# A change to a kernel

A Trainium2 kernel in Tile. Each change is traced through the code before it is run; then its result is given, and at the end why.

## The inputs

From the reference program:

~~~python
D_MODEL = 1024
BATCH = 1
SEQ = 256
DEPTH = 2
MLA_HEADS = 8
MLA_NOPE_DIM = 64
MLA_ROPE_DIM = 32
MLA_V_DIM = 64
MLA_Q_RANK = 384
MLA_KV_RANK = 256
MLA_QK_DIM = MLA_NOPE_DIM + MLA_ROPE_DIM
MOBA_HEADS = 8
MOBA_HEAD_DIM = 64
MOBA_WIDTH = MOBA_HEADS * MOBA_HEAD_DIM
MOBA_BLOCK = 256
MOBA_TOPK = 3
MOBA_Q_CHUNK = 16
CONV_CH = 512
CONV_WIDTH = 31
D_FF = 2816
FFN_CONV_WIDTH = 3
ATTN_Q_BLOCK = 128
ROPE_THETA = 10000.0
NORM_EPS = 1e-6
N_BRANCH = 3
D_IN = MLA_Q_RANK + MLA_KV_RANK + MLA_ROPE_DIM + 3 * MOBA_WIDTH + 2 * CONV_CH + N_BRANCH * D_MODEL
kernel_name = 'hybrid_mla_moba_conformer_convffn_adaln'
~~~

The reference program's inputs, by name, type and shape:

~~~text
x: float32 [1, 256, 1024]
c: float32 [1, 1024]
positions: int32 [1, 256]
w_mod: float32 [2, 1024, 6144]
b_mod: float32 [2, 6144]
mix_norm_g: float32 [2, 1024]
w_in: float32 [2, 1024, 6304]
mla_q_norm_g: float32 [2, 384]
w_uq: float32 [2, 384, 768]
mla_kv_norm_g: float32 [2, 256]
w_ukv: float32 [2, 256, 1024]
mla_qn_nope_g: float32 [2, 64]
mla_qn_rope_g: float32 [2, 32]
mla_kn_nope_g: float32 [2, 64]
mla_kn_rope_g: float32 [2, 32]
w_mla_o: float32 [2, 512, 1024]
moba_qn_g: float32 [2, 64]
moba_kn_g: float32 [2, 64]
w_moba_o: float32 [2, 512, 1024]
conv_dw_w: float32 [2, 31, 512]
conv_dw_b: float32 [2, 512]
conv_ln_g: float32 [2, 512]
conv_ln_b: float32 [2, 512]
w_conv_pw2: float32 [2, 512, 1024]
b_conv_pw2: float32 [2, 1024]
w_out: float32 [2, 1024, 1024]
ffn_norm_g: float32 [2, 1024]
w_up: float32 [2, 1024, 5632]
ffn_dw_w: float32 [2, 3, 5632]
ffn_dw_b: float32 [2, 5632]
w_down: float32 [2, 2816, 1024]
~~~

## The kernel

This version passes the check below. Parts that the changes do not touch are left out, as marked.

~~~python
import math
from contextlib import ExitStack
import concourse.bass as bass
import concourse.tile as tile
from concourse import mybir
from concourse._compat import with_exitstack
from concourse.masks import make_causal_mask, make_identity
F32 = mybir.dt.float32
F32R = mybir.dt.float32r
BF16 = mybir.dt.bfloat16
I32 = mybir.dt.int32
AF = mybir.ActivationFunctionType
ALU = mybir.AluOpType
AX = mybir.AxisListType
P = 128
S = 256
NB = 2
D = 1024
KD = 8
L = 2
H = 8
NF = 22
EPS = 1e-6
MASKED = -1e30
MAGIC = 12582912.0
COLS = {}
# ... lines 27 to 34 left out
NCOL = _o
def _two_pi_parts():
    parts, rest = [], 2.0 * math.pi
    for _ in range(4):
        e = math.floor(math.log2(rest))
        q = 2.0 ** (e - 11)
        p = math.floor(rest / q) * q
        parts.append(p)
        rest -= p
    return parts
@with_exitstack
def trunk_kernel(ctx, tc, xT, crow, ccol, pos, invf, modb_d, cols_d, grow_d, wm0, wm, win1, wv,
                 wci, wgc, wgab, wuq, wukv, wo3, wout, wup, wdn, out):
    nc = tc.nc
    te, ac, ve, gp, sy = nc.tensor, nc.scalar, nc.vector, nc.gpsimd, nc.sync
    cst = ctx.enter_context(tc.tile_pool(name="cst", bufs=1))
    per = ctx.enter_context(tc.tile_pool(name="per", bufs=1))
    wk = ctx.enter_context(tc.tile_pool(name="wk", bufs=2))
    psp = ctx.enter_context(tc.tile_pool(name="psp", bufs=4, space=bass.MemoryType.PSUM))
    uid = [0]
    def nm(s):
        uid[0] += 1
        return f"{s}_{uid[0]}"
    def psa():
        return psp.tile([P, 512], F32, tag="psa", name=nm("psa"), bufs=5)
    def psb():
        return psp.tile([P, 512], F32, tag="psb", name=nm("psb"), bufs=3)
    def e1():
        return wk.tile([P, S], F32, tag="e1", name=nm("e1"), bufs=6)
    def mq(n=D):
        return wk.tile([P, n], F32, tag="mq", name=nm("mq"), bufs=4)
    def ma(n=768):
        return wk.tile([P, n], F32, tag="ma", name=nm("ma"), bufs=4)
    def b2():
        return wk.tile([P, 512], F32, tag="b2", name=nm("b2"), bufs=3)
    def small(n, tag="sm", bufs=12):
        return wk.tile([P, n], F32, tag=tag, name=nm(tag), bufs=bufs)
    def wload(src, n):
        t = wk.tile([P, 2048], F32, tag="raw", name=nm("raw"), bufs=3)
        sy.dma_start(t[:, :n], src)
        return t
    hi_tags = [("whi", 4)]
    lo_tags = [("wlo", 3)]
    turn = [0]
    def split(raw):
        n = raw.shape[1]
        turn[0] += 1
        th, nh = hi_tags[turn[0] % len(hi_tags)]
        tl, nl = lo_tags[turn[0] % len(lo_tags)]
        hi = wk.tile([P, 1024], F32R, tag=th, name=nm("whi"), bufs=nh)
        lo = wk.tile([P, 1024], F32R, tag=tl, name=nm("wlo"), bufs=nl)
        ac.activation(hi[:, :n], raw, AF.Copy)
        ve.tensor_tensor(lo[:, :n], raw, hi[:, :n].bitcast(F32), op=ALU.subtract)
        return hi, lo
    def split2(raw, n, c):
        per_piece = max(1, 1024 // c)
        res = []
        for k0 in range(0, n, per_piece):
            kn = min(per_piece, n - k0)
            hi, lo = split(raw[:, k0 * c:(k0 + kn) * c])
            for k in range(kn):
                res.append((hi[:, k * c:(k + 1) * c], lo[:, k * c:(k + 1) * c]))
        return res
    def mm3(o, a, b, start, stop):
        te.matmul(o, a[0], b[0], start=start, stop=False)
        te.matmul(o, a[0], b[1], start=False, stop=False)
        te.matmul(o, a[1], b[0], start=False, stop=stop)
    ident = cst.tile([P, P], F32, name="ident")
    make_identity(nc, ident)
    identb = cst.tile([P, P], BF16, name="identb")
    make_identity(nc, identb)
    maskb = cst.tile([P, P], BF16, name="maskb")
    make_causal_mask(nc, maskb, MASKED)
    ones = cst.tile([P, 1], F32, name="ones")
    ve.memset(ones, 1.0)
    mean_w = cst.tile([P, P], F32, name="mean_w")
    ve.memset(mean_w, 1.0 / 512.0)
    mhalf = cst.tile([P, 24], F32, name="mhalf")
    ve.memset(mhalf, -0.5)
    x = per.tile([P, KD, S], F32, name="x")
# ... lines 115 to 118 left out
    cc = per.tile([P, KD], F32, name="cc")
    sy.dma_start(cc, ccol)
    modb = per.tile([P, L, 48], F32, name="modb")
    sy.dma_start(modb, modb_d)
    col, grow = {}, {}
    def load_cols(l):
        t = wk.tile([P, NCOL], F32, tag="col", name=nm("col"), bufs=1)
        sy.dma_start(t, cols_d[l])
        col[l] = t
        t = wk.tile([P, 192], F32, tag="grow", name=nm("grow"), bufs=1)
        sy.dma_start(t, grow_d[l])
        grow[l] = t
    load_cols(0)
    posi = per.tile([P, NB], I32, name="posi")
    sy.dma_start(posi, pos)
    invt = per.tile([P, 48], F32, name="invt")
    sy.dma_start(invt, invf)
    def cv(l, name):
        a, b = COLS[name]
        return col[l][:, a:b]
    def silu_inplace(dst, src, n, th):
        ac.activation(th, src, AF.Tanh, scale=0.5)
        ve.scalar_tensor_tensor(dst, th, 1.0, src, op0=ALU.add, op1=ALU.mult)
        ve.tensor_scalar(dst, dst, 0.5, None, op0=ALU.mult)
    cact = per.tile([P, KD], F32, name="cact")
# ... lines 144 to 147 left out
    mod = [per.tile([P, 48], F32, name=f"mod{l}") for l in range(L)]
    def mod_first(k):
        raw = wload(wm0[k], 2048)
        acc = small(2, "m0", 4)
        for i in range(2):
            junk = mq()
            ve.scalar_tensor_tensor(junk, raw[:, i * D:(i + 1) * D], 1.0, ca_row,
                                    op0=ALU.mult, op1=ALU.mult, accum_out=acc[:, i:i + 1])
            ve.tensor_tensor(mod[0][:, i * 8 + k:i * 8 + k + 1], acc[:, i:i + 1],
                             modb[:, 0, i * 8 + k:i * 8 + k + 1], op=ALU.add)
# ... lines 158 to 169 left out
        pt = psa()
# ... lines 171 to 177 left out
    def mod_rounds(*rounds):
        for l, r in rounds:
            yield from mod_round(l, r)
    def step(gen, n=1):
        for _ in range(n):
            next(gen, None)
    posf = per.tile([P, NB], F32, name="posf")
    ve.tensor_copy(posf, posi)
    trig = per.tile([P, 2, 96], F32, name="trig")
    def make_trig():
        ang = e1()[:, 0:192]
        for i in range(2):
            for b in range(NB):
                ve.tensor_scalar(ang[:, i * 96 + b * 48:i * 96 + b * 48 + 48], invt, posf[:, b:b + 1], None,
                                 op0=ALU.mult)
        kk = e1()[:, 0:192]
        kh = e1()[:, 0:192]
        for i in range(2):
            ve.tensor_scalar(kk[:, i * 96:i * 96 + 96], ang[:, i * 96:i * 96 + 96], 1.0 / (2.0 * math.pi),
                             0.25 * i, op0=ALU.mult, op1=ALU.add)
        ve.tensor_scalar(kk, kk, MAGIC, None, op0=ALU.add)
        ve.tensor_scalar(kk, kk, -MAGIC, None, op0=ALU.add)
        ve.tensor_scalar(kh, kk, 1.0 / 2048.0, None, op0=ALU.mult)
        ve.tensor_scalar(kh, kh, MAGIC, None, op0=ALU.add)
        ve.tensor_scalar(kh, kh, -MAGIC, None, op0=ALU.add)
        ve.tensor_scalar(kh, kh, 2048.0, None, op0=ALU.mult)
        ve.tensor_tensor(kk, kk, kh, op=ALU.subtract)
        c1, c2, c3, c4 = _two_pi_parts()
        for kt, c in ((kh, c1), (kk, c1), (kh, c2), (kk, c2), (kh, c3), (kk, c3), (kh, c4)):
            ve.scalar_tensor_tensor(ang, kt, -c, ang, op0=ALU.mult, op1=ALU.add)
        ve.tensor_scalar(ang[:, 96:192], ang[:, 96:192], math.pi / 2.0, None, op0=ALU.add)
        ve.tensor_scalar(ang, ang, 3.1415925, -3.1415925, op0=ALU.min, op1=ALU.max)
        ac.activation(trig.rearrange("p a b -> p (a b)"), ang, AF.Sin)
    cs2a = per.tile([P, 2, NB, 32], F32, name="cs2a")
    cs2b = per.tile([P, 2, NB, 64], F32, name="cs2b")
    def make_bases():
        tv = trig.rearrange("p i (b f) -> p i b f", b=NB)
        for dst, lo, w in ((cs2a, 0, 16), (cs2b, 16, 32)):
            sn = tv[:, 0, :, lo:lo + w]
            cs = tv[:, 1, :, lo:lo + w]
            ve.tensor_copy(dst[:, 0, :, 0:w], cs)
            ve.tensor_copy(dst[:, 0, :, w:2 * w], cs)
            ve.tensor_copy(dst[:, 1, :, 0:w], sn)
            ve.tensor_scalar(dst[:, 1, :, w:2 * w], sn, -1.0, None, op0=ALU.mult)
    def make_tables(l):
        ta = wk.tile([P, 2, NB, 2, 32], F32, tag="ta", name=nm("ta"), bufs=1)
        tb = wk.tile([P, 2, NB, 2, 64], F32, tag="tb", name=nm("tb"), bufs=1)
        for t, base, g, w in ((ta, cs2a, grow[l][:, 0:64], 32), (tb, cs2b, grow[l][:, 64:192], 64)):
            for i in range(2):
                for qk in range(2):
                    ve.tensor_tensor(t[:, i, :, qk, :], base[:, i, :, :],
                                     g[:, qk * w:(qk + 1) * w].unsqueeze(1).to_broadcast([P, NB, w]),
                                     op=ALU.mult)
        return ta, tb
    def rstd_of(ssum, n, scale):
        r = small(n, "rs", 8)
        ve.tensor_scalar(r, ssum, scale, EPS, op0=ALU.mult, op1=ALU.add)
        gp.tensor_tensor(r, r, mhalf[:, :n], op=ALU.pow)
        return r
    def sq_sums(srcs):
        st = psb()
        n = len(srcs)
        for k, src in enumerate(srcs):
            sq = e1()
            ac.activation(sq, src, AF.Square)
            for b in range(NB):
                te.matmul(st[:, b:b + 1], sq[:, b * P:(b + 1) * P], ones,
                          start=(k == 0 and b == 0), stop=(k == n - 1 and b == 1))
        return st[:, 0:NB]
    def bcast_rows(r):
        bc = psb()
        for b in range(NB):
            te.matmul(bc[:, b * P:(b + 1) * P], r[:, b:b + 1].to_broadcast([P, P]), ident,
                      start=True, stop=True)
        return bc[:, 0:S]
    def norm_stats():
        return bcast_rows(rstd_of(sq_sums([x[:, k, :] for k in range(KD)]), NB, 1.0 / D))
    def norm_tile(k, bc, gs, sh, hh, hl):
        t = e1()
        ve.scalar_tensor_tensor(t, x[:, k, :], gs, bc, op0=ALU.mult, op1=ALU.mult)
        ac.activation(hh[:, k, :], t, AF.Identity, bias=sh)
        ve.scalar_tensor_tensor(hl[:, k, :], t, sh, hh[:, k, :].bitcast(F32), op0=ALU.add, op1=ALU.subtract)
    def mod_gain(l, part, gname, lo=0, hi=8):
        t = small(hi - lo, "gs", 12)
        ve.scalar_tensor_tensor(t, mod[l][:, part * 8 + lo:part * 8 + hi], 1.0, cv(l, gname)[:, lo:hi],
                                op0=ALU.add, op1=ALU.mult)
        return t
    def new_h():
        hh = wk.tile([P, KD, S], F32R, tag="hh", name=nm("hh"), bufs=1)
        hl = wk.tile([P, KD, S], F32R, tag="hl", name=nm("hl"), bufs=1)
        return hh, hl
    def rope(dst1, dst2, a, b, w):
        ve.tensor_tensor(dst1, a[..., 0:w], b[..., w:2 * w], op=ALU.add)
        ve.tensor_tensor(dst2, a[..., w:2 * w], b[..., 0:w], op=ALU.add)
    def attn4(qT, kT, kdim, v, vd, scale, scq, oth, otl, oslot):
# ... lines 273 to 297 left out
        slots = []
        for h in range(4):
            pr = wk.tile([P, 384], F32, tag="p", name=nm("p"), bufs=3)
# ... lines 301 to 306 left out
            while len(slots) >= 4:
# ... lines 308 to 311 left out
                pt = wk.tile([P, 512], F32, tag="pT", name=nm("pT"), bufs=3)
# ... lines 313 to 334 left out
    def layer(l):
# ... lines 336 to 339 left out
        if l == 0:
            bcs = e1()
            ve.tensor_copy(bcs, bc)
            bc = bcs
        hh, hl = new_h()
        if l == 1:
            gs1 = mod_gain(l, 1, "mix_g")
        pq = [psb() for _ in range(2)]
        pkv = psb()
        pqk = [[psa() for _ in range(2)] for _ in range(2)]
        for k in range(KD):
# ... lines 351 to 357 left out
            w1 = split(raw[:, 0:672])
            w2 = split(raw[:, 672:1696])
            st, sp = (k == 0), (k == KD - 1)
            for b in range(NB):
                a = (hh[:, k, b * P:(b + 1) * P], hl[:, k, b * P:(b + 1) * P])
                mm3(pq[b][:, 0:416], a, [w[:, 0:416] for w in w1], st, sp)
                mm3(pkv[:, b * S:(b + 1) * S], a, [w[:, 416:672] for w in w1], st and b == 0, sp and b == 1)
                for i in range(2):
                    mm3(pqk[b][i], a, [w[:, i * 512:(i + 1) * 512] for w in w2], st, sp)
# ... lines 367 to 370 left out
        mods = mod_rounds((0, 1), (0, 2)) if l == 0 else mod_rounds((1, 2))
        qlh = wk.tile([P, 4, S], F32R, tag="lh0", name=nm("qlh"), bufs=1)
        qll = wk.tile([P, 4, S], F32R, tag="lh1", name=nm("qll"), bufs=1)
        klt = wk.tile([P, 4, S], F32R, tag="lh2", name=nm("klt"), bufs=1)
        klh, kll = klt[:, 0:2, :], klt[:, 2:4, :]
        lats = []
        lrs = []
        krs = []
        for b in range(NB):
            lat = ma(640)
            ac.activation(lat[:, 0:384], pq[b][:, 0:384], AF.Copy)
            ac.activation(lat[:, 384:640], pkv[:, b * S:(b + 1) * S], AF.Copy)
            kr = small(128, "kr", 2)
            ac.activation(kr[:, 96:128], pq[b][:, 384:416], AF.Copy)
            krs.append(kr)
            lss = small(3, "lss", 2)
            jk = b2()
            for i, (src, n) in enumerate(((lat[:, 0:384], 384), (lat[:, 384:640], 256), (kr[:, 96:128], 32))):
                ac.activation(jk[:, 0:n], src, AF.Square, scale=n ** -0.5, accum_out=lss[:, i:i + 1])
            lrs.append(rstd_of(lss, 3, 1.0))
            lats.append(lat)
        for g0, n, gname, dh, dl, off in ((0, 3, "q_g", qlh, qll, 0), (0, 2, "kv_g", klh, kll, 384)):
            for c in range(n):
                pt = psb()
                for b in range(NB):
                    te.transpose(pt[:, b * P:(b + 1) * P], lats[b][:, off + c * P:off + (c + 1) * P], ident)
                gcol = cv(l, gname)[:, c:c + 1]
                ac.activation(dh[:, c, :], pt[:, 0:S], AF.Identity, scale=gcol)
                ve.scalar_tensor_tensor(dl[:, c, :], pt[:, 0:S], gcol, dh[:, c, :].bitcast(F32),
                                        op0=ALU.mult, op1=ALU.subtract)
        qks = []
        for b in range(NB):
            t = mq()
            for i in range(2):
                ac.activation(t[:, i * 512:(i + 1) * 512], pqk[b][i], AF.Copy)
            qks.append(t)
        pv = [psb() for _ in range(2)]
        for u in range(2):
            raw = wload(wv[l, u], 2048)
            for kk, w in enumerate(split2(raw, 4, 512)):
                k = 4 * u + kk
                for b in range(NB):
                    mm3(pv[b], (hh[:, k, b * P:(b + 1) * P], hl[:, k, b * P:(b + 1) * P]), w, k == 0, k == KD - 1)
        vb = wk.tile([P, NB, 512], F32, tag="vb", name=nm("vb"), bufs=1)
        for b in range(NB):
            ac.activation(vb[:, b, :], pv[b], AF.Copy)
        qa = []
        kvs = []
        wq = split2(wload(wuq[l, :, 0:1536], 1536), 2, 768) + split2(wload(wuq[l, :, 1536:2304], 768), 1, 768)
        for b in range(NB):
            t = ma()
            for i in range(2):
                pp = psb()
                for k in range(3):
                    mm3(pp[:, 0:384], (qlh[:, k, b * P:(b + 1) * P], qll[:, k, b * P:(b + 1) * P]),
                        [w[:, i * 384:(i + 1) * 384] for w in wq[k]], k == 0, k == 2)
                ac.activation(t[:, i * 384:(i + 1) * 384], pp[:, 0:384], AF.Copy, scale=lrs[b][:, 0:1])
            qa.append(t)
        wkv = split2(wload(wukv[l], 2048), 2, 1024)
        for b in range(NB):
            t = wk.tile([P, H, P], F32, tag="kv", name=nm("kv"), bufs=2)
            tf = t.rearrange("p h c -> p (h c)")
            for i in range(2):
                pp = psb()
                for k in range(2):
                    mm3(pp, (klh[:, k, b * P:(b + 1) * P], kll[:, k, b * P:(b + 1) * P]),
                        [w[:, i * 512:(i + 1) * 512] for w in wkv[k]], k == 0, k == 1)
                ac.activation(tf[:, i * 512:(i + 1) * 512], pp, AF.Copy, scale=lrs[b][:, 1:2])
            kvs.append(t)
        qTb = wk.tile([P, 4, S], F32, tag="qkT", name=nm("qTb"), bufs=3)
        kTb = wk.tile([P, 4, S], F32, tag="qkT", name=nm("kTb"), bufs=3)
        scb = []
        for b in range(NB):
            sq = mq()
            ac.activation(sq, qks[b], AF.Square)
            ss = small(16, "ss", 2)
            ve.tensor_reduce(ss, sq.rearrange("p (g d) -> p g d", d=64), axis=AX.X, op=ALU.add)
            rr = rstd_of(ss, 16, 1.0 / 64.0)
            sc = small(8, "scb", 4)
            ve.tensor_scalar(sc, rr[:, 0:8], 64 ** -0.5, None, op0=ALU.mult)
            scb.append(sc)
            ra = qks[b]
            rb = mq()
            for t, i in ((rb, 1), (ra, 0)):
                for qk in range(2):
                    ve.tensor_tensor(t[:, qk * 512:(qk + 1) * 512].rearrange("p (h d) -> p h d", h=H),
# ... lines 457 to 463 left out
            for i, dst in ((0, qTb), (1, kTb)):
                pt = psa()
                for c in range(4):
                    te.transpose(pt[:, c * P:(c + 1) * P], ra[:, i * 512 + c * P:i * 512 + (c + 1) * P], ident)
                ac.activation(dst[:, :, b * P:(b + 1) * P], pt.rearrange("p (c t) -> p c t", c=4), AF.Copy)
        oah = wk.tile([P, 4, S], F32R, tag="oah", name=nm("oah"), bufs=1)
        oal = wk.tile([P, 4, S], F32R, tag="oal", name=nm("oal"), bufs=1)
        obh = wk.tile([P, 4, S], F32R, tag="obh", name=nm("obh"), bufs=1)
        obl = wk.tile([P, 4, S], F32R, tag="obl", name=nm("obl"), bufs=1)
        for g in range(2):
            attn4(lambda h: qTb[64 * g:64 * g + 64, h, :], lambda h: kTb[64 * g:64 * g + 64, h, :], 64,
                  lambda h, kb: vb[:, kb, (2 * h + g) * 64:(2 * h + g + 1) * 64], 64, None,
                  [scb[b][:, g::2] for b in range(NB)], obh, obl, 2 * g)
        gk = small(1, "gk", 2)
        ve.memset(gk, 1.0)
        ve.tensor_tensor(gk[0:64, :], cv(l, "nq_g")[0:64, :], cv(l, "nk_g")[0:64, :], op=ALU.mult)
        kfs = []
        for b in range(NB):
            q3 = qa[b].rearrange("p (h c) -> p h c", h=H)
            sq = ma()
            ac.activation(sq, qa[b], AF.Square)
            s3 = sq.rearrange("p (h c) -> p h c", h=H)
# ... lines 486 to 512 left out
            rope(kr[:, 0:16], kr[:, 16:32], kr[:, 32:64], kr[:, 64:96], 16)
            ve.tensor_copy(kf[:, :, 64:96], kr[:, 0:32].unsqueeze(1).to_broadcast([P, H, 32]))
            kfs.append(kf)
        for g in range(2):
            qT = wk.tile([P, 4, S], F32, tag="qkT", name=nm("qT"), bufs=3)
            kT = wk.tile([P, 4, S], F32, tag="qkT", name=nm("kT"), bufs=3)
            for b in range(NB):
                q3 = qa[b].rearrange("p (h c) -> p h c", h=H)
                for src, dst, sc in ((q3, qT, 1.0), (kfs[b], kT, gk[0:96, :])):
                    pt = psa()
                    for h in range(4):
                        te.transpose(pt[0:96, h * P:(h + 1) * P], src[:, 4 * g + h, :], ident)
                    ac.activation(dst[0:96, :, b * P:(b + 1) * P], pt[0:96, :].rearrange("p (h t) -> p h t", h=4),
                                  AF.Copy, scale=sc)
            attn4(lambda h: qT[0:96, h, :], lambda h: kT[0:96, h, :], 96,
                  lambda h, kb, g=g: kvs[kb][:, 4 * g + h, 64:128], 64, 96 ** -0.5, None, oah, oal, 2 * g)
        upad = wk.tile([P, 4, S + 30], F32, tag="lh0", name=nm("upad"), bufs=1)
        ve.memset(upad[:, :, 0:30], 0.0)
        cacc = wk.tile([P, 4, S], F32, tag="lh2", name=nm("cacc"), bufs=1)
        cw = wk.tile([P, 124], F32, tag="cw", name=nm("cw"), bufs=1)
        ve.tensor_scalar(cw, cv(l, "cdw_w"), 0.5, None, op0=ALU.mult)
        for j in range(4):
            pp = psb()
            for k, w in enumerate(split2(wload(wci[l, j], 2048), 8, 256)):
                for i in range(2):
                    mm3(pp[:, i * S:(i + 1) * S], [t[:, i * P:(i + 1) * P] for t in w],
                        (hh[:, k, :], hl[:, k, :]), k == 0 and i == 0, k == KD - 1 and i == 1)
            step(mods)
            th = e1()
            ac.activation(th, pp[:, S:2 * S], AF.Tanh, scale=0.5)
            ve.scalar_tensor_tensor(upad[:, j, 30:30 + S], th, 1.0, pp[:, 0:S], op0=ALU.add, op1=ALU.mult)
        thc = wk.tile([P, KD, S], F32, tag="thc", name=nm("thc"), bufs=1)
        for u in range(4):
            pp = psb()
            for k, w in enumerate(split2(wload(wgc[l, u], 2048), 8, 256)):
                for i in range(2):
                    mm3(pp[:, i * S:(i + 1) * S], [t[:, i * P:(i + 1) * P] for t in w],
                        (hh[:, k, :], hl[:, k, :]), k == 0 and i == 0, k == KD - 1 and i == 1)
            ac.activation(thc[:, 2 * u:2 * u + 2, :].rearrange("p c t -> p (c t)"), pp, AF.Tanh, scale=0.5)
            step(mods)
        for j in range(4):
            aj = cacc[:, j, :]
            ve.tensor_scalar(aj, upad[:, j, 0:S], cw[:, j * 31:j * 31 + 1], cv(l, "cdw_b")[:, j:j + 1],
                             op0=ALU.mult, op1=ALU.add)
            for t in range(1, 31):
                ve.scalar_tensor_tensor(aj, upad[:, j, t:t + S], cw[:, j * 31 + t:j * 31 + t + 1], aj,
                                        op0=ALU.mult, op1=ALU.add)
        mean = psb()
        for j in range(4):
            te.matmul(mean[:, 0:S], mean_w, cacc[:, j, :], start=(j == 0), stop=(j == 3))
        for j in range(4):
            ve.tensor_tensor(cacc[:, j, :], cacc[:, j, :], mean[:, 0:S], op=ALU.subtract)
        cbc = bcast_rows(rstd_of(sq_sums([cacc[:, j, :] for j in range(4)]), NB, 1.0 / 512.0))
        hg = small(8, "hg", 2)
        ve.tensor_scalar(hg[:, 0:4], cv(l, "ln_g"), 0.5, None, op0=ALU.mult)
        ve.tensor_scalar(hg[:, 4:8], cv(l, "ln_b"), 0.5, None, op0=ALU.mult)
        uh = wk.tile([P, 4, S], F32R, tag="lh0", name=nm("uh"), bufs=1)
        ul = wk.tile([P, 4, S], F32R, tag="lh1", name=nm("ul"), bufs=1)
        for j in range(4):
            y = e1()
            ve.tensor_tensor(y, cacc[:, j, :], cbc, op=ALU.mult)
            th = e1()
            ac.activation(th, y, AF.Tanh, scale=hg[:, j:j + 1], bias=hg[:, 4 + j:5 + j])
            z = e1()
            ac.activation(z, y, AF.Identity, scale=cv(l, "ln_g")[:, j:j + 1], bias=cv(l, "ln_b")[:, j:j + 1])
            ve.scalar_tensor_tensor(z, th, 1.0, z, op0=ALU.add, op1=ALU.mult)
            ac.activation(uh[:, j, :], z, AF.Copy)
            ve.tensor_tensor(ul[:, j, :], z, uh[:, j, :].bitcast(F32), op=ALU.subtract)
        g1h = small(8, "g1h", 2)
        ve.tensor_scalar(g1h, mod[l][:, 16:24], 0.5, None, op0=ALU.mult)
# ... lines 583 to 585 left out
        def project(j):
            if not acc:
                acc.extend(psa() for _ in range(4))
            if j % 2 == 0:
                wor[:] = split2(wload(wout[l, j // 2], 2048), 2, 1024)
            for n in range(KD):
                mm3(acc[n // 2][:, (n % 2) * S:(n % 2 + 1) * S], [t[:, n * P:(n + 1) * P] for t in wor[j % 2]],
                    merged[j], j == 0 and n % 2 == 0, j == KD - 1 and n % 2 == 1)
        brs = ((oah, oal), (obh, obl), (uh, ul))
        for j in range(KD):
            pg = psb()
            for k, w in enumerate(split2(wload(wgab[l, j], 2048), 8, 256)):
                for i in range(2):
                    mm3(pg[:, i * S:(i + 1) * S], [t[:, i * P:(i + 1) * P] for t in w],
                        (hh[:, k, :], hl[:, k, :]), k == 0 and i == 0, k == KD - 1 and i == 1)
            thg = b2()
            ac.activation(thg, pg, AF.Tanh, scale=0.5)
            wo = split2(wload(wo3[l, j], 1536), 3, 512)
            pab = psb()
# ... lines 605 to 616 left out
            mh = wk.tile([P, S], F32R, tag="mh", name=nm("mh"), bufs=3)
            ml = wk.tile([P, S], F32R, tag="ml", name=nm("ml"), bufs=3)
# ... lines 619 to 624 left out
        project(KD - 1)
        step(mods, 16)
        for n in range(KD):
            ve.scalar_tensor_tensor(x[:, n, :], acc[n // 2][:, (n % 2) * S:(n % 2 + 1) * S], g1h[:, n:n + 1],
                                    x[:, n, :], op0=ALU.mult, op1=ALU.add)
        gs2 = mod_gain(l, 4, "ffn_g")
        bc = norm_stats()
        hh, hl = new_h()
        for k in range(KD):
            norm_tile(k, bc, gs2[:, k:k + 1], mod[l][:, 24 + k:25 + k], hh, hl)
        fw = wk.tile([P, 3, 44], F32, tag="fw", name=nm("fw"), bufs=1)
        fb = wk.tile([P, 44], F32, tag="fb", name=nm("fb"), bufs=1)
# ... lines 637 to 643 left out
        mods = mod_rounds((1, 0), (1, 1)) if l == 0 else iter(())
        def down(j):
            if not acc2:
                acc2.extend(psa() for _ in range(4))
            w = split2(wload(wdn[l, j], 1024), 1, 1024)[0]
            for n in range(KD):
                mm3(acc2[n // 2][:, (n % 2) * S:(n % 2 + 1) * S], [t[:, n * P:(n + 1) * P] for t in w],
                    acts[j], j == 0 and n % 2 == 0, j == NF - 1 and n % 2 == 1)
        hi_tags[:] = [("whi", 4), ("mq", 4)]
        lo_tags[:] = [("wlo", 3), ("qkT", 3)]
        for j in range(NF):
            pp = psb()
            for k, w in enumerate(split2(wload(wup[l, j], 2048), 8, 256)):
                for i in range(2):
# ... lines 658 to 673 left out
            mh = wk.tile([P, S], F32R, tag="mh", name=nm("mh"), bufs=3)
            ml = wk.tile([P, S], F32R, tag="ml", name=nm("ml"), bufs=3)
# ... lines 676 to 682 left out
        hi_tags[:] = [("whi", 4)]
        lo_tags[:] = [("wlo", 3)]
        for n in range(KD):
            ve.scalar_tensor_tensor(x[:, n, :], acc2[n // 2][:, (n % 2) * S:(n % 2 + 1) * S],
# ... lines 687 to 691 left out
def _layouts(x, c, positions, w_mod, b_mod, mix_norm_g, w_in, mla_q_norm_g, w_uq, mla_kv_norm_g, w_ukv,
# ... lines 693 to 696 left out
    def colz(v):
        return v.reshape(L, -1, P).transpose(0, 2, 1)
    def kp(w):
        return w.reshape(L, -1, P, w.shape[-1])
    def units(w, n):
        k = w.shape[1] // P
        return w.reshape(L, k, P, -1, n).transpose(0, 3, 2, 1, 4).reshape(L, -1, P, k * n)
# ... lines 704 to 713 left out
    cols = np.concatenate([parts[n] for n in COLS], axis=2)
    grow = np.concatenate([mla_qn_rope_g, mla_kn_rope_g, moba_qn_g, moba_kn_g], axis=1)
    inv = [1.0 / (np.float32(10000.0) ** (np.arange(0, d, 2, dtype=np.float32) / np.float32(d))) for d in (32, 64)]
    gates = w_in[:, :, 3232:].reshape(L, D, 3, KD, P)
    ci = w_in[:, :, 2208:3232].reshape(L, D, 2, 4, P)
    moba_o = w_moba_o.reshape(L, 4, 2, 64, D).transpose(0, 2, 1, 3, 4).reshape(L, 512, D)
    o3 = np.stack([w_mla_o, moba_o, w_conv_pw2], axis=1).reshape(L, 3, 4, P, KD, P)
    ab = w_up.reshape(L, D, 2, NF, P)
    a = {
# ... lines 723 to 729 left out
        "grow": np.broadcast_to(grow[:, None, :], (L, P, 192)),
        "wm0": w_mod[0, :, 0:2048].reshape(D, 2, KD, P).transpose(2, 3, 1, 0).reshape(KD, P, 2048),
        "wm": w_mod.reshape(L, KD, P, 3, 2048).transpose(0, 3, 1, 2, 4),
        "win1": kp(np.concatenate([w_in[:, :, 0:384], w_in[:, :, 640:672], w_in[:, :, 384:640], w_in[:, :, 672:1696]], axis=2)),
        "wv": w_in[:, :, 1696:2208].reshape(L, 2, 4, P, 512).transpose(0, 1, 3, 2, 4).reshape(L, 2, P, 2048),
        "wci": units(ci.transpose(0, 1, 3, 2, 4).reshape(L, D, D), 256),
        "wgc": units(gates[:, :, 2].reshape(L, D, D), 256),
        "wgab": units(gates[:, :, 0:2].transpose(0, 1, 3, 2, 4).reshape(L, D, 2 * D), 256),
        "wuq": w_uq.reshape(L, 3, P, 768).transpose(0, 2, 1, 3).reshape(L, P, 2304),
        "wukv": w_ukv.reshape(L, 2, P, D).transpose(0, 2, 1, 3).reshape(L, P, 2 * D),
# ... lines 740 to 743 left out
    }
    return {k: np.ascontiguousarray(v) for k, v in a.items()}
_ORDER = ["xT", "crow", "ccol", "pos", "invf", "modb", "cols", "grow", "wm0", "wm", "win1", "wv", "wci", "wgc", "wgab",
          "wuq", "wukv", "wo3", "wout", "wup", "wdn"]
def kernel(**inputs):
    import numpy as _np
    import concourse.bacc as _bacc
    from concourse.bass_utils import run_bass_kernel_spmd as _run
    laid = _layouts(**{k: _np.asarray(v) for k, v in inputs.items()})
    nc = _bacc.Bacc("TRN2", target_bir_lowering=False, num_devices=1)
    arrays, args = {}, []
    for n in _ORDER:
        arrays[f"in_{n}"] = laid[n]
        args.append(nc.dram_tensor(f"in_{n}", laid[n].shape, mybir.dt.from_np(laid[n].dtype),
                                   kind="ExternalInput").ap())
    o = nc.dram_tensor("out_0_dram", (P, KD, S), F32, kind="ExternalOutput").ap()
    with tile.TileContext(nc) as tc:
        trunk_kernel(tc, *args, o)
    r = _run(nc, [arrays], core_ids=[0])
    got = r.results[0]["out_0_dram"]
    return _np.ascontiguousarray(got.transpose(2, 1, 0)).reshape(1, S, D)
~~~

## The check

Each version is built for the chip and then run in the instruction-level simulator with its race detector on. The run must end, and the outputs must be finite and agree with the reference within bounds. A version can fail by a data race, a semaphore race, a deadlock, NaN or inf, wrong values, a read of memory that it has not written, or a refusal by the build. The simulator fills memory that was never written with NaN and refuses most reads of bytes that still belong to an earlier tile. Tile gives a tile its slot at its first write; tiles of one tag take their slots in the order in which the code first writes them, while other ready work may be reordered; a deadlock over slots is found when the kernel is built.

## Change 1, to the kernel above

~~~diff
--- before.py
+++ after.py
@@ -43,8 +43,8 @@
         rest -= p
     return parts
 @with_exitstack
-def trunk_kernel(ctx, tc, xT, crow, ccol, pos, invf, modb_d, cols_d, grow_d, wm0, wm, win1, wv,
-                 wci, wgc, wgab, wuq, wukv, wo3, wout, wup, wdn, out):
+def trunk_kernel(ctx, tc, xT, crow, ccol, pos, invf, modb_d, cols_d, grow_d, wm0, wm, win1, wqkv,
+                  wgc, wgab, wuq, wukv, wo3, wout, wup, wdn, out):
     nc = tc.nc
     te, ac, ve, gp, sy = nc.tensor, nc.scalar, nc.vector, nc.gpsimd, nc.sync
     cst = ctx.enter_context(tc.tile_pool(name="cst", bufs=1))
@@ -62,7 +62,7 @@
     def e1():
         return wk.tile([P, S], F32, tag="e1", name=nm("e1"), bufs=6)
     def mq(n=D):
-        return wk.tile([P, n], F32, tag="mq", name=nm("mq"), bufs=4)
+        return wk.tile([P, n], F32, tag="mq", name=nm("mq"), bufs=3)
     def ma(n=768):
         return wk.tile([P, n], F32, tag="ma", name=nm("ma"), bufs=4)
     def b2():
@@ -73,7 +73,7 @@
         t = wk.tile([P, 2048], F32, tag="raw", name=nm("raw"), bufs=3)
         sy.dma_start(t[:, :n], src)
         return t
-    hi_tags = [("whi", 4)]
+    hi_tags = [("whi", 3)]
     lo_tags = [("wlo", 3)]
     turn = [0]
     def split(raw):
@@ -344,9 +344,15 @@
         hh, hl = new_h()
         if l == 1:
             gs1 = mod_gain(l, 1, "mix_g")
+        def rows(pp, w, k, b, start, stop):
+            mm3(pp, (hh[:, k, b * P:(b + 1) * P], hl[:, k, b * P:(b + 1) * P]), w, start, stop)
+        def cols2(pp, w, k, first, last):
+            for i in range(2):
+                mm3(pp[:, i * S:(i + 1) * S], [t[:, i * P:(i + 1) * P] for t in w],
+                    (hh[:, k, :], hl[:, k, :]), first and i == 0, last and i == 1)
         pq = [psb() for _ in range(2)]
         pkv = psb()
-        pqk = [[psa() for _ in range(2)] for _ in range(2)]
+        pci = [psa() for _ in range(4)]
         for k in range(KD):
             if l == 0:
                 mod_first(k)
@@ -359,11 +365,10 @@
             w2 = split(raw[:, 672:1696])
             st, sp = (k == 0), (k == KD - 1)
             for b in range(NB):
-                a = (hh[:, k, b * P:(b + 1) * P], hl[:, k, b * P:(b + 1) * P])
-                mm3(pq[b][:, 0:416], a, [w[:, 0:416] for w in w1], st, sp)
-                mm3(pkv[:, b * S:(b + 1) * S], a, [w[:, 416:672] for w in w1], st and b == 0, sp and b == 1)
-                for i in range(2):
-                    mm3(pqk[b][i], a, [w[:, i * 512:(i + 1) * 512] for w in w2], st, sp)
+                rows(pq[b][:, 0:416], [w[:, 0:416] for w in w1], k, b, st, sp)
+                rows(pkv[:, b * S:(b + 1) * S], [w[:, 416:672] for w in w1], k, b, st and b == 0, sp and b == 1)
+            for j in range(4):
+                cols2(pci[j], [w[:, j * S:(j + 1) * S] for w in w2], k, st, sp)
         if l == 0:
             make_trig()
             make_bases()
@@ -373,74 +378,86 @@
         qll = wk.tile([P, 4, S], F32R, tag="lh1", name=nm("qll"), bufs=1)
         klt = wk.tile([P, 4, S], F32R, tag="lh2", name=nm("klt"), bufs=1)
         klh, kll = klt[:, 0:2, :], klt[:, 2:4, :]
-        lats = []
-        lrs = []
-        krs = []
-        for b in range(NB):
+        lats, lrs, krs = [], [], []
+        def lat_evac(b):
             lat = ma(640)
             ac.activation(lat[:, 0:384], pq[b][:, 0:384], AF.Copy)
             ac.activation(lat[:, 384:640], pkv[:, b * S:(b + 1) * S], AF.Copy)
             kr = small(128, "kr", 2)
             ac.activation(kr[:, 96:128], pq[b][:, 384:416], AF.Copy)
+            lats.append(lat)
             krs.append(kr)
+        def lat_rstd(b):
             lss = small(3, "lss", 2)
             jk = b2()
-            for i, (src, n) in enumerate(((lat[:, 0:384], 384), (lat[:, 384:640], 256), (kr[:, 96:128], 32))):
+            for i, (src, n) in enumerate(((lats[b][:, 0:384], 384), (lats[b][:, 384:640], 256),
+                                          (krs[b][:, 96:128], 32))):
                 ac.activation(jk[:, 0:n], src, AF.Square, scale=n ** -0.5, accum_out=lss[:, i:i + 1])
             lrs.append(rstd_of(lss, 3, 1.0))
-            lats.append(lat)
-        for g0, n, gname, dh, dl, off in ((0, 3, "q_g", qlh, qll, 0), (0, 2, "kv_g", klh, kll, 384)):
-            for c in range(n):
-                pt = psb()
-                for b in range(NB):
-                    te.transpose(pt[:, b * P:(b + 1) * P], lats[b][:, off + c * P:off + (c + 1) * P], ident)
-                gcol = cv(l, gname)[:, c:c + 1]
-                ac.activation(dh[:, c, :], pt[:, 0:S], AF.Identity, scale=gcol)
-                ve.scalar_tensor_tensor(dl[:, c, :], pt[:, 0:S], gcol, dh[:, c, :].bitcast(F32),
-                                        op0=ALU.mult, op1=ALU.subtract)
-        qks = []
-        for b in range(NB):
-            t = mq()
-            for i in range(2):
-                ac.activation(t[:, i * 512:(i + 1) * 512], pqk[b][i], AF.Copy)
-            qks.append(t)
-        pv = [psb() for _ in range(2)]
-        for u in range(2):
-            raw = wload(wv[l, u], 2048)
-            for kk, w in enumerate(split2(raw, 4, 512)):
-                k = 4 * u + kk
-                for b in range(NB):
-                    mm3(pv[b], (hh[:, k, b * P:(b + 1) * P], hl[:, k, b * P:(b + 1) * P]), w, k == 0, k == KD - 1)
+        def lat_T():
+            for n, gname, dh, dl, off in ((3, "q_g", qlh, qll, 0), (2, "kv_g", klh, kll, 384)):
+                for c in range(n):
+                    pt = psb()
+                    for b in range(NB):
+                        te.transpose(pt[:, b * P:(b + 1) * P], lats[b][:, off + c * P:off + (c + 1) * P], ident)
+                    gcol = cv(l, gname)[:, c:c + 1]
+                    ac.activation(dh[:, c, :], pt[:, 0:S], AF.Identity, scale=gcol)
+                    ve.scalar_tensor_tensor(dl[:, c, :], pt[:, 0:S], gcol, dh[:, c, :].bitcast(F32),
+                                            op0=ALU.mult, op1=ALU.subtract)
+        upad = wk.tile([P, 4, S + 30], F32, tag="upad", name=nm("upad"), bufs=1)
+        ve.memset(upad[:, :, 0:30], 0.0)
+        cw = wk.tile([P, 124], F32, tag="cw", name=nm("cw"), bufs=1)
+        ve.tensor_scalar(cw, cv(l, "cdw_w"), 0.5, None, op0=ALU.mult)
+        def glu(j):
+            th = e1()
+            ac.activation(th, pci[j][:, S:2 * S], AF.Tanh, scale=0.5)
+            ve.scalar_tensor_tensor(upad[:, j, 30:30 + S], th, 1.0, pci[j][:, 0:S], op0=ALU.add, op1=ALU.mult)
+        qks = [None, None]
         vb = wk.tile([P, NB, 512], F32, tag="vb", name=nm("vb"), bufs=1)
-        for b in range(NB):
-            ac.activation(vb[:, b, :], pv[b], AF.Copy)
-        qa = []
-        kvs = []
-        wq = split2(wload(wuq[l, :, 0:1536], 1536), 2, 768) + split2(wload(wuq[l, :, 1536:2304], 768), 1, 768)
-        for b in range(NB):
-            t = ma()
-            for i in range(2):
-                pp = psb()
-                for k in range(3):
-                    mm3(pp[:, 0:384], (qlh[:, k, b * P:(b + 1) * P], qll[:, k, b * P:(b + 1) * P]),
-                        [w[:, i * 384:(i + 1) * 384] for w in wq[k]], k == 0, k == 2)
-                ac.activation(t[:, i * 384:(i + 1) * 384], pp[:, 0:384], AF.Copy, scale=lrs[b][:, 0:1])
-            qa.append(t)
-        wkv = split2(wload(wukv[l], 2048), 2, 1024)
-        for b in range(NB):
-            t = wk.tile([P, H, P], F32, tag="kv", name=nm("kv"), bufs=2)
-            tf = t.rearrange("p h c -> p (h c)")
-            for i in range(2):
-                pp = psb()
-                for k in range(2):
-                    mm3(pp, (klh[:, k, b * P:(b + 1) * P], kll[:, k, b * P:(b + 1) * P]),
-                        [w[:, i * 512:(i + 1) * 512] for w in wkv[k]], k == 0, k == 1)
-                ac.activation(tf[:, i * 512:(i + 1) * 512], pp, AF.Copy, scale=lrs[b][:, 1:2])
-            kvs.append(t)
-        qTb = wk.tile([P, 4, S], F32, tag="qkT", name=nm("qTb"), bufs=3)
-        kTb = wk.tile([P, 4, S], F32, tag="qkT", name=nm("kTb"), bufs=3)
-        scb = []
-        for b in range(NB):
+        def proj_qkv(i):
+            pp = [psa() for _ in range(2)]
+            for u in range(2):
+                for kk, w in enumerate(split2(wload(wqkv[l, i, u], 2048), 4, 512)):
+                    k = 4 * u + kk
+                    for b in range(NB):
+                        rows(pp[b], w, k, b, k == 0, k == KD - 1)
+            for b in range(NB):
+                if i < 2:
+                    if qks[b] is None:
+                        qks[b] = mq()
+                    ac.activation(qks[b][:, i * 512:(i + 1) * 512], pp[b], AF.Copy)
+                else:
+                    ac.activation(vb[:, b, :], pp[b], AF.Copy)
+        qa, kvs = [], []
+        def up_q():
+            wq = split2(wload(wuq[l, :, 0:1536], 1536), 2, 768) + split2(wload(wuq[l, :, 1536:2304], 768), 1, 768)
+            for b in range(NB):
+                t = ma()
+                for i in range(2):
+                    pp = psb()
+                    for k in range(3):
+                        mm3(pp[:, 0:384], (qlh[:, k, b * P:(b + 1) * P], qll[:, k, b * P:(b + 1) * P]),
+                            [w[:, i * 384:(i + 1) * 384] for w in wq[k]], k == 0, k == 2)
+                    ac.activation(t[:, i * 384:(i + 1) * 384], pp[:, 0:384], AF.Copy, scale=lrs[b][:, 0:1])
+                qa.append(t)
+        def up_kv():
+            wkv = split2(wload(wukv[l], 2048), 2, 1024)
+            for b in range(NB):
+                t = wk.tile([P, H, P], F32, tag="kv", name=nm("kv"), bufs=2)
+                tf = t.rearrange("p h c -> p (h c)")
+                for i in range(2):
+                    pp = psb()
+                    for k in range(2):
+                        mm3(pp, (klh[:, k, b * P:(b + 1) * P], kll[:, k, b * P:(b + 1) * P]),
+                            [w[:, i * 512:(i + 1) * 512] for w in wkv[k]], k == 0, k == 1)
+                    ac.activation(tf[:, i * 512:(i + 1) * 512], pp, AF.Copy, scale=lrs[b][:, 1:2])
+                kvs.append(t)
+        qTb, kTb, scb = [], [], []
+        def moba_prep(b):
+            if b == 0:
+                pair = wk.tile([P, 2, 4, S], F32, tag="qkT", name=nm("qkTb"), bufs=2)
+                qTb.append(pair[:, 0])
+                kTb.append(pair[:, 1])
             sq = mq()
             ac.activation(sq, qks[b], AF.Square)
             ss = small(16, "ss", 2)
@@ -450,7 +467,7 @@
             ve.tensor_scalar(sc, rr[:, 0:8], 64 ** -0.5, None, op0=ALU.mult)
             scb.append(sc)
             ra = qks[b]
-            rb = mq()
+            rb = sq
             for t, i in ((rb, 1), (ra, 0)):
                 for qk in range(2):
                     ve.tensor_tensor(t[:, qk * 512:(qk + 1) * 512].rearrange("p (h d) -> p h d", h=H),
@@ -461,7 +478,7 @@
             rope(av[..., 0:32], av[..., 32:64], av, bv, 32)
             kview = ra[:, 512:1024].rearrange("p (h d) -> p h d", h=H)
             ve.tensor_tensor(kview, kview, rr[:, 8:16].unsqueeze(2).to_broadcast([P, H, 64]), op=ALU.mult)
-            for i, dst in ((0, qTb), (1, kTb)):
+            for i, dst in ((0, qTb[0]), (1, kTb[0])):
                 pt = psa()
                 for c in range(4):
                     te.transpose(pt[:, c * P:(c + 1) * P], ra[:, i * 512 + c * P:i * 512 + (c + 1) * P], ident)
@@ -470,15 +487,15 @@
         oal = wk.tile([P, 4, S], F32R, tag="oal", name=nm("oal"), bufs=1)
         obh = wk.tile([P, 4, S], F32R, tag="obh", name=nm("obh"), bufs=1)
         obl = wk.tile([P, 4, S], F32R, tag="obl", name=nm("obl"), bufs=1)
-        for g in range(2):
-            attn4(lambda h: qTb[64 * g:64 * g + 64, h, :], lambda h: kTb[64 * g:64 * g + 64, h, :], 64,
+        def moba_attn(g):
+            attn4(lambda h: qTb[0][64 * g:64 * g + 64, h, :], lambda h: kTb[0][64 * g:64 * g + 64, h, :], 64,
                   lambda h, kb: vb[:, kb, (2 * h + g) * 64:(2 * h + g + 1) * 64], 64, None,
                   [scb[b][:, g::2] for b in range(NB)], obh, obl, 2 * g)
         gk = small(1, "gk", 2)
         ve.memset(gk, 1.0)
         ve.tensor_tensor(gk[0:64, :], cv(l, "nq_g")[0:64, :], cv(l, "nk_g")[0:64, :], op=ALU.mult)
         kfs = []
-        for b in range(NB):
+        def mla_prep(b):
             q3 = qa[b].rearrange("p (h c) -> p h c", h=H)
             sq = ma()
             ac.activation(sq, qa[b], AF.Square)
@@ -513,9 +530,9 @@
             rope(kr[:, 0:16], kr[:, 16:32], kr[:, 32:64], kr[:, 64:96], 16)
             ve.tensor_copy(kf[:, :, 64:96], kr[:, 0:32].unsqueeze(1).to_broadcast([P, H, 32]))
             kfs.append(kf)
-        for g in range(2):
-            qT = wk.tile([P, 4, S], F32, tag="qkT", name=nm("qT"), bufs=3)
-            kT = wk.tile([P, 4, S], F32, tag="qkT", name=nm("kT"), bufs=3)
+        def mla_attn(g):
+            pair = wk.tile([P, 2, 4, S], F32, tag="qkT", name=nm("qkT"), bufs=2)
+            qT, kT = pair[:, 0], pair[:, 1]
             for b in range(NB):
                 q3 = qa[b].rearrange("p (h c) -> p h c", h=H)
                 for src, dst, sc in ((q3, qT, 1.0), (kfs[b], kT, gk[0:96, :])):
@@ -526,60 +543,83 @@
                                   AF.Copy, scale=sc)
             attn4(lambda h: qT[0:96, h, :], lambda h: kT[0:96, h, :], 96,
                   lambda h, kb, g=g: kvs[kb][:, 4 * g + h, 64:128], 64, 96 ** -0.5, None, oah, oal, 2 * g)
-        upad = wk.tile([P, 4, S + 30], F32, tag="lh0", name=nm("upad"), bufs=1)
-        ve.memset(upad[:, :, 0:30], 0.0)
-        cacc = wk.tile([P, 4, S], F32, tag="lh2", name=nm("cacc"), bufs=1)
-        cw = wk.tile([P, 124], F32, tag="cw", name=nm("cw"), bufs=1)
-        ve.tensor_scalar(cw, cv(l, "cdw_w"), 0.5, None, op0=ALU.mult)
-        for j in range(4):
-            pp = psb()
-            for k, w in enumerate(split2(wload(wci[l, j], 2048), 8, 256)):
-                for i in range(2):
-                    mm3(pp[:, i * S:(i + 1) * S], [t[:, i * P:(i + 1) * P] for t in w],
-                        (hh[:, k, :], hl[:, k, :]), k == 0 and i == 0, k == KD - 1 and i == 1)
-            step(mods)
-            th = e1()
-            ac.activation(th, pp[:, S:2 * S], AF.Tanh, scale=0.5)
-            ve.scalar_tensor_tensor(upad[:, j, 30:30 + S], th, 1.0, pp[:, 0:S], op0=ALU.add, op1=ALU.mult)
         thc = wk.tile([P, KD, S], F32, tag="thc", name=nm("thc"), bufs=1)
-        for u in range(4):
+        def gate_c(u):
             pp = psb()
             for k, w in enumerate(split2(wload(wgc[l, u], 2048), 8, 256)):
-                for i in range(2):
-                    mm3(pp[:, i * S:(i + 1) * S], [t[:, i * P:(i + 1) * P] for t in w],
-                        (hh[:, k, :], hl[:, k, :]), k == 0 and i == 0, k == KD - 1 and i == 1)
+                cols2(pp, w, k, k == 0, k == KD - 1)
             ac.activation(thc[:, 2 * u:2 * u + 2, :].rearrange("p c t -> p (c t)"), pp, AF.Tanh, scale=0.5)
-            step(mods)
-        for j in range(4):
-            aj = cacc[:, j, :]
+        cacc = []
+        def conv(j):
+            if j == 0:
+                cacc.append(wk.tile([P, 4, S], F32, tag="lh2", name=nm("cacc"), bufs=1))
+            aj = cacc[0][:, j, :]
             ve.tensor_scalar(aj, upad[:, j, 0:S], cw[:, j * 31:j * 31 + 1], cv(l, "cdw_b")[:, j:j + 1],
                              op0=ALU.mult, op1=ALU.add)
             for t in range(1, 31):
                 ve.scalar_tensor_tensor(aj, upad[:, j, t:t + S], cw[:, j * 31 + t:j * 31 + t + 1], aj,
                                         op0=ALU.mult, op1=ALU.add)
-        mean = psb()
+        uhl = []
+        def conv_norm():
+            ca = cacc[0]
+            mean = psb()
+            for j in range(4):
+                te.matmul(mean[:, 0:S], mean_w, ca[:, j, :], start=(j == 0), stop=(j == 3))
+            for j in range(4):
+                ve.tensor_tensor(ca[:, j, :], ca[:, j, :], mean[:, 0:S], op=ALU.subtract)
+            cbc = bcast_rows(rstd_of(sq_sums([ca[:, j, :] for j in range(4)]), NB, 1.0 / 512.0))
+            hg = small(8, "hg", 2)
+            ve.tensor_scalar(hg[:, 0:4], cv(l, "ln_g"), 0.5, None, op0=ALU.mult)
+            ve.tensor_scalar(hg[:, 4:8], cv(l, "ln_b"), 0.5, None, op0=ALU.mult)
+            uh = wk.tile([P, 4, S], F32R, tag="lh0", name=nm("uh"), bufs=1)
+            ul = wk.tile([P, 4, S], F32R, tag="lh1", name=nm("ul"), bufs=1)
+            for j in range(4):
+                y = e1()
+                ve.tensor_tensor(y, ca[:, j, :], cbc, op=ALU.mult)
+                th = e1()
+                ac.activation(th, y, AF.Tanh, scale=hg[:, j:j + 1], bias=hg[:, 4 + j:5 + j])
+                z = e1()
+                ac.activation(z, y, AF.Identity, scale=cv(l, "ln_g")[:, j:j + 1], bias=cv(l, "ln_b")[:, j:j + 1])
+                ve.scalar_tensor_tensor(z, th, 1.0, z, op0=ALU.add, op1=ALU.mult)
+                ac.activation(uh[:, j, :], z, AF.Copy)
+                ve.tensor_tensor(ul[:, j, :], z, uh[:, j, :].bitcast(F32), op=ALU.subtract)
+            uhl.extend((uh, ul))
+        for b in range(NB):
+            lat_evac(b)
         for j in range(4):
-            te.matmul(mean[:, 0:S], mean_w, cacc[:, j, :], start=(j == 0), stop=(j == 3))
-        for j in range(4):
-            ve.tensor_tensor(cacc[:, j, :], cacc[:, j, :], mean[:, 0:S], op=ALU.subtract)
-        cbc = bcast_rows(rstd_of(sq_sums([cacc[:, j, :] for j in range(4)]), NB, 1.0 / 512.0))
-        hg = small(8, "hg", 2)
-        ve.tensor_scalar(hg[:, 0:4], cv(l, "ln_g"), 0.5, None, op0=ALU.mult)
-        ve.tensor_scalar(hg[:, 4:8], cv(l, "ln_b"), 0.5, None, op0=ALU.mult)
-        uh = wk.tile([P, 4, S], F32R, tag="lh0", name=nm("uh"), bufs=1)
-        ul = wk.tile([P, 4, S], F32R, tag="lh1", name=nm("ul"), bufs=1)
-        for j in range(4):
-            y = e1()
-            ve.tensor_tensor(y, cacc[:, j, :], cbc, op=ALU.mult)
-            th = e1()
-            ac.activation(th, y, AF.Tanh, scale=hg[:, j:j + 1], bias=hg[:, 4 + j:5 + j])
-            z = e1()
-            ac.activation(z, y, AF.Identity, scale=cv(l, "ln_g")[:, j:j + 1], bias=cv(l, "ln_b")[:, j:j + 1])
-            ve.scalar_tensor_tensor(z, th, 1.0, z, op0=ALU.add, op1=ALU.mult)
-            ac.activation(uh[:, j, :], z, AF.Copy)
-            ve.tensor_tensor(ul[:, j, :], z, uh[:, j, :].bitcast(F32), op=ALU.subtract)
-        g1h = small(8, "g1h", 2)
-        ve.tensor_scalar(g1h, mod[l][:, 16:24], 0.5, None, op0=ALU.mult)
+            glu(j)
+        for b in range(NB):
+            lat_rstd(b)
+        lat_T()
+        proj_qkv(0)
+        up_q()
+        up_kv()
+        proj_qkv(1)
+        mla_prep(0)
+        step(mods)
+        mla_prep(1)
+        proj_qkv(2)
+        step(mods)
+        mla_attn(0)
+        moba_prep(0)
+        moba_prep(1)
+        gate_c(0)
+        step(mods)
+        mla_attn(1)
+        gate_c(1)
+        step(mods)
+        conv(0)
+        moba_attn(0)
+        gate_c(2)
+        step(mods)
+        conv(1)
+        moba_attn(1)
+        gate_c(3)
+        step(mods)
+        conv(2)
+        conv(3)
+        conv_norm()
+        uh, ul = uhl
         wor = []
         acc = []
         merged = []
@@ -595,9 +635,7 @@
         for j in range(KD):
             pg = psb()
             for k, w in enumerate(split2(wload(wgab[l, j], 2048), 8, 256)):
-                for i in range(2):
-                    mm3(pg[:, i * S:(i + 1) * S], [t[:, i * P:(i + 1) * P] for t in w],
-                        (hh[:, k, :], hl[:, k, :]), k == 0 and i == 0, k == KD - 1 and i == 1)
+                cols2(pg, w, k, k == 0, k == KD - 1)
             thg = b2()
             ac.activation(thg, pg, AF.Tanh, scale=0.5)
             wo = split2(wload(wo3[l, j], 1536), 3, 512)
@@ -624,6 +662,8 @@
                 project(j - 1)
         project(KD - 1)
         step(mods, 16)
+        g1h = small(8, "g1h", 2)
+        ve.tensor_scalar(g1h, mod[l][:, 16:24], 0.5, None, op0=ALU.mult)
         for n in range(KD):
             ve.scalar_tensor_tensor(x[:, n, :], acc[n // 2][:, (n % 2) * S:(n % 2 + 1) * S], g1h[:, n:n + 1],
                                     x[:, n, :], op0=ALU.mult, op1=ALU.add)
@@ -649,8 +689,8 @@
             for n in range(KD):
                 mm3(acc2[n // 2][:, (n % 2) * S:(n % 2 + 1) * S], [t[:, n * P:(n + 1) * P] for t in w],
                     acts[j], j == 0 and n % 2 == 0, j == NF - 1 and n % 2 == 1)
-        hi_tags[:] = [("whi", 4), ("mq", 4)]
-        lo_tags[:] = [("wlo", 3), ("qkT", 3)]
+        hi_tags[:] = [("whi", 3), ("mq", 3)]
+        lo_tags[:] = [("wlo", 3), ("qkT", 2)]
         for j in range(NF):
             pp = psb()
             for k, w in enumerate(split2(wload(wup[l, j], 2048), 8, 256)):
@@ -680,7 +720,7 @@
             if j >= 1:
                 down(j - 1)
         down(NF - 1)
-        hi_tags[:] = [("whi", 4)]
+        hi_tags[:] = [("whi", 3)]
         lo_tags[:] = [("wlo", 3)]
         for n in range(KD):
             ve.scalar_tensor_tensor(x[:, n, :], acc2[n // 2][:, (n % 2) * S:(n % 2 + 1) * S],
@@ -715,7 +755,7 @@
     grow = np.concatenate([mla_qn_rope_g, mla_kn_rope_g, moba_qn_g, moba_kn_g], axis=1)
     inv = [1.0 / (np.float32(10000.0) ** (np.arange(0, d, 2, dtype=np.float32) / np.float32(d))) for d in (32, 64)]
     gates = w_in[:, :, 3232:].reshape(L, D, 3, KD, P)
-    ci = w_in[:, :, 2208:3232].reshape(L, D, 2, 4, P)
+    ci = w_in[:, :, 2208:3232].reshape(L, D, 2, 4, P).transpose(0, 1, 3, 2, 4).reshape(L, D, D)
     moba_o = w_moba_o.reshape(L, 4, 2, 64, D).transpose(0, 2, 1, 3, 4).reshape(L, 512, D)
     o3 = np.stack([w_mla_o, moba_o, w_conv_pw2], axis=1).reshape(L, 3, 4, P, KD, P)
     ab = w_up.reshape(L, D, 2, NF, P)
@@ -730,9 +770,8 @@
         "grow": np.broadcast_to(grow[:, None, :], (L, P, 192)),
         "wm0": w_mod[0, :, 0:2048].reshape(D, 2, KD, P).transpose(2, 3, 1, 0).reshape(KD, P, 2048),
         "wm": w_mod.reshape(L, KD, P, 3, 2048).transpose(0, 3, 1, 2, 4),
-        "win1": kp(np.concatenate([w_in[:, :, 0:384], w_in[:, :, 640:672], w_in[:, :, 384:640], w_in[:, :, 672:1696]], axis=2)),
-        "wv": w_in[:, :, 1696:2208].reshape(L, 2, 4, P, 512).transpose(0, 1, 3, 2, 4).reshape(L, 2, P, 2048),
-        "wci": units(ci.transpose(0, 1, 3, 2, 4).reshape(L, D, D), 256),
+        "win1": kp(np.concatenate([w_in[:, :, 0:384], w_in[:, :, 640:672], w_in[:, :, 384:640], ci], axis=2)),
+        "wqkv": w_in[:, :, 672:2208].reshape(L, 2, 4, P, 3, 512).transpose(0, 4, 1, 3, 2, 5).reshape(L, 3, 2, P, 2048),
         "wgc": units(gates[:, :, 2].reshape(L, D, D), 256),
         "wgab": units(gates[:, :, 0:2].transpose(0, 1, 3, 2, 4).reshape(L, D, 2 * D), 256),
         "wuq": w_uq.reshape(L, 3, P, 768).transpose(0, 2, 1, 3).reshape(L, P, 2304),
@@ -743,7 +782,7 @@
         "wdn": kp(w_down),
     }
     return {k: np.ascontiguousarray(v) for k, v in a.items()}
-_ORDER = ["xT", "crow", "ccol", "pos", "invf", "modb", "cols", "grow", "wm0", "wm", "win1", "wv", "wci", "wgc", "wgab",
+_ORDER = ["xT", "crow", "ccol", "pos", "invf", "modb", "cols", "grow", "wm0", "wm", "win1", "wqkv", "wgc", "wgab",
           "wuq", "wukv", "wo3", "wout", "wup", "wdn"]
 def kernel(**inputs):
     import numpy as _np
~~~

### Trace

1. The hunks in order, without judgement.
   - Signature: `wv` and `wci` become `wqkv`.
   - Tags: `mq` goes from 4 to 3 slots, and `whi` from 4 to 3.
   - Projection loop: helpers `rows` and `cols2` appear. `pqk` (4 `psa`) becomes `pci` (4 `psa`), fed by `w2`.
   - Latents: these become `lat_evac`, `lat_rstd` and `lat_T`. `upad` gets its own tag, and `cw` and `glu` move early.
   - Projections: `proj_qkv(i)` takes 2 `psa` and writes `qks` (`mq`) or `vb`. `up_q` and `up_kv` are wrapped.
   - `moba_prep`: one `[P, 2, 4, S]` pair on `qkT` (2 slots), with `rb = sq`.
   - `mla_prep`, `mla_attn`, `gate_c`, `conv` and `conv_norm` are functions, called in a new order with six `step(mods)`.
   - `g1h` moves after `step(mods, 16)`.
   - FFN tags become ("mq", 3) and ("qkT", 2).
   - Host: `ci` is transposed into `win1`, and `wqkv` is laid out.

2. SBUF bytes per partition.
   - `mq` changes by -4096 and `whi` by -4096.
   - `qkT` was 3 x 4096 = 12288 and becomes 2 x 8192 = 16384, so +4096.
   - `upad` is 4 x 286 x 4 = 4576, newly separate. `lh0` was sized by it and falls to 4096, so +4576 - 480 = +4096.
   - The sum is 0, so the space equals that of the passing version. PSUM stays at 5 + 3 = 8 banks.

3. Is the `win1` row right? Its widths are 384 + 32 + 256 + 1024 = 1696, and `w2` splits columns 672:1696.
   - `ci` goes from (L, D, 2, 4, P) to (L, D, 4, 2, P), so block j of 256 holds 128 value columns, then 128 gate columns.
   - `cols2(pci[j], [w[:, j * S:(j + 1) * S] ...])` takes i=0 to `[0:256]` and i=1 to `[256:512]`.
   - `glu` applies Tanh to `pci[j][:, S:2 * S]` and multiplies by `[:, 0:S]`, the same pairing as the removed `wci` path.

4. Is `wqkv` right? Columns 672:2208 are 1536 = 3 x 512. The reshape (L, 2, 4, P, 3, 512), transposed (0, 4, 1, 3, 2, 5), gives (L, 3, 2, P, 4, 512).
   - `wqkv[l, i, u]` is [P, 2048] with four k blocks. For i=0, u=0, kk=0, k is 0. For i=1, u=0, kk=3, k is 3. For i=2, u=1, kk=3, k is 7, where `stop` holds.
   - q and k go to `qks[b]` halves 0 and 1, and v goes to `vb`. Both halves are written before `moba_prep`.

5. Accumulation in shared banks. In `pci[j]`, start is true only at k=0, i=0. On trn2 it clears the written bits of the whole 2 KiB bank (the Trainium skill, "PSUM — Partial Sum Buffer").
   - At k=0, i=1 starts false onto clear bits and overwrites. Matmuls start and complete in program order, and k=1 through k=7 add.
   - Bank use is 4 `psa` beside 3 `psb`. In `proj_qkv` each b owns a bank, with start at k=0.

6. Does `whi` at 3 slots stall for ever? `split` takes one hi and one lo per call, and `wlo` was already 3.
   - `up_q` holds three splits (2 + 1) while both b run. That uses exactly 3 hi and 3 lo.
   - In the merge loop, `wor` holds 2 in `project(0)` and one from there to `project(1)`, leaving two hi and two lo for the `wgab` and `wo` pieces in between. `wgab` piece 0 serves k=0..3 only, so its matmuls do not need piece 1, and it can be released while piece 1 waits for a slot, should it have to. `wo` likewise has pieces of 2 and 1 blocks.
   - Each hi is read by the same matmul groups as its lo, plus the subtraction that makes the lo. The old lo limit already imposed this progress.

7. `mq` with 3 slots. `proj_qkv(0)` writes `qks[0]` and `qks[1]`, and `moba_prep(0)` takes the third as `sq`.
   - `rb = sq` needs no fourth. The Square result is reduced into `ss` before `t = rb` overwrites it, and Tile tracks that tile access.
   - `moba_prep(1)` needs `sq` again. Slot 3 is free once the last read of `rb` in `moba_prep(0)` is done, and `qks[0]` is released after its transposes. Neither release needs `moba_prep(1)`.
   - The body of `mod_round` is partly left out. It now runs while `qks` is held, and whether it keeps an `mq` tile across a yield cannot be read. This is an open uncertainty, not a finding.

8. `qkT` with 2 slots. First writes come in the order `mla_attn(0)` pair A, `moba_prep(0)` pair B, `mla_attn(1)` pair C.
   - C waits for A, which is released by the matmuls of `mla_attn(0)`. B lives until `moba_attn(1)`, and nothing in `mla_attn(1)` reads B.
   - In the FFN, `lo` takes [P, 1024], 4096 bytes, in an 8192-byte slot. Each alternating piece is consumed by its own matmuls, so one live slot per tag suffices.

9. Single-slot tags. `lh0`, `lh1` and `lh2` carry `qlh`, `qll` and `klt`, read last in `up_q` and `up_kv`.
   - `cacc` (`lh2`) is first written in `conv(0)`, after `up_kv`. `uh` and `ul` come later in `conv_norm`.
   - `upad` must live from `glu(0)` to `conv(3)`, overlapping `qlh`. Its own tag removes that clash. Columns 0:30 are zeroed and 30:286 are written for j=0..3, so tap t=30 reads 30:286.

10. PSUM order. `lat_evac` for both b reads `pq` and `pkv` before `lat_T` asks for `psb`, and those evacuations need no other bank.
   - `glu(0..3)` releases four `psa`. `proj_qkv` needs 2, of which one is already free. Its evacuation also needs no further bank.
   - `attn4` is partly left out; its calls remain separate and nothing is emitted inside them.

11. `ma` order stays lats (2), qa (2), then the tiles of `mla_prep`, so its peak is no higher. `kr` has 2 and `kv` has 2, both used up by the end of `mla_attn(1)`. Of the `rs` tiles, `lrs` is read before the moba `rr` tiles are made.

12. Late names: `hh` and `hl` are rebound in the FFN, and the closures `rows`, `cols2` and `gate_c` read them late. Every call comes before the rebinding. `qTb[0]`, `uhl`, `cacc[0]`, `lrs`, `krs` and `gk` are all filled before use.

13. Is `mod` read too early? Columns 16:24 belong to round 1, and the visible steps before the merge drop from 8 to 6.
   - The old `g1h` position would then be doubtful, but it now follows `step(mods, 16)`, ahead of the x update. For l=1 that part was scheduled in layer 0's FFN.
   - A round's `pt = psa()` can come while `acc` holds four `psa`, and the fifth serves it.

14. Operand legality: `glu` has one PSUM input, `pci`, beside SBUF `th`. ScalarE reads PSUM. The one `gp` call still sees only `r` and `mhalf`, in SBUF. Matmul outputs are at most 512 fp32 columns.

15. Weighing: no printed line yields a fault. The riskiest new access is the second `mq` user while `qks` stays live, closed on the printed lines by `rb = sq` and three slots. What remains is `mod_round` now running inside that window; if it held `mq` tiles, a slot deadlock would be the failure. The forecast is a pass.

Verdict before the run: it passes the check (chance of passing: 76 in 100).

### Result

The version passed the check.

## Why change 1 passed

A near version deadlocked:

~~~text
DeadlockException: Deadlock detected!
Tile col_928_5862 (needed by I-5863, InstDMACopy from kernel.py::126) is waiting for a slot of tag 'col' of pool 'wk' (bufs=1); all of that tag's slots are held by col_2_97.
Tile kT_284_1413 (needed by I-1425, InstActivation from kernel.py::541) is waiting for a slot of tag 'qkT' of pool 'wk' (bufs=3); all of that tag's slots are held by kTb_263_1289, qT_283_1412, qTb_262_1288.
Tile psb_428_2282 (needed by I-2284, InstMatmult from kernel.py::99) is waiting for a slot of tag 'psb' of pool 'psp' (bufs=3); all of that tag's slots are held by psb_395_2072, psb_407_2143, psb_416_2211.
[cut]
~~~

From that version to this one (the hunks that bear on the fault; 5 others are left out):

~~~diff
--- before.py
+++ after.py
@@ -456,6 +456,7 @@
         def moba_prep(b):
             if b == 0:
-                qTb.append(wk.tile([P, 4, S], F32, tag="qkT", name=nm("qTb"), bufs=3))
-                kTb.append(wk.tile([P, 4, S], F32, tag="qkT", name=nm("kTb"), bufs=3))
+                pair = wk.tile([P, 2, 4, S], F32, tag="qkT", name=nm("qkTb"), bufs=2)
+                qTb.append(pair[:, 0])
+                kTb.append(pair[:, 1])
             sq = mq()
             ac.activation(sq, qks[b], AF.Square)
@@ -531,6 +532,6 @@
             kfs.append(kf)
         def mla_attn(g):
-            qT = wk.tile([P, 4, S], F32, tag="qkT", name=nm("qT"), bufs=3)
-            kT = wk.tile([P, 4, S], F32, tag="qkT", name=nm("kT"), bufs=3)
+            pair = wk.tile([P, 2, 4, S], F32, tag="qkT", name=nm("qkT"), bufs=2)
+            qT, kT = pair[:, 0], pair[:, 1]
             for b in range(NB):
                 q3 = qa[b].rearrange("p (h c) -> p h c", h=H)
~~~

The easiest place to break was the `qkT` tag. The calls run `mla_attn(0)`, `moba_prep(0)`, `moba_prep(1)`, `mla_attn(1)`, `moba_attn(0)`, `moba_attn(1)`, so the moba operands stay live across a whole `mla_attn(1)`. That is two q/k sets live at once, four halves of `[P, 4, S]`.

The near version gave them one tile each with `bufs=3`. Its message shows the result: `kT_284` waits while `kTb_263`, `qT_283` and `qTb_262` hold all slots. The `qTb` and `kTb` tiles are released only by `moba_attn(1)`. That work likely waits behind `mla_attn(1)`, because attention tiles of one tag (`p`, `pT`) are first written in code order. `mla_attn(1)` in turn needs `kT`. The `col` and `psb` waits are likely consequences.

Here `pair = wk.tile([P, 2, 4, S], F32, tag="qkT", ..., bufs=2)` takes both halves in one slot. The mla_attn(0) pair and the moba pair fill the two slots. The mla_attn(1) pair waits only for the first, whose readers come earlier. No half can be stranded without its partner.

The first kernel also had three single slots, but ran both moba attention calls before creating any mla `qT`, so the moba tiles could be released first. The rule is the stated slot rule, and the message shows it failing.

On a chip. No chip run of this version is shown, and a pass in the simulator leaves that open.

The trace in hindsight. Step 8 decided it: it listed pairs A, B and C in first-write order and saw that C waits for A alone. It also said that B lives until `moba_attn(1)`, but it did not draw out that this call comes after `mla_attn(1)`, so that B holds its slot while C is in use, and step 15 ranked `mq` as the riskiest place where `qkT` was. Recounted: `qkT` is 2 x 8192 = 16384 bytes, and the four size changes of step 2 sum to 0. Steps 7, 10 and 13 leaned on left-out lines of `mod_round` or `attn4`. The pass settles the doubt in steps 7 and 15 about slots held across a yield: the build found no deadlock.

To carry over. When attention calls are reordered so that one head group's q/k tiles stay live across another group's attention, count the live tiles of the tag against `bufs`, and check that enough holders have their last readers before the waiting tile's users in code order to free the slots it needs.
